# A change to a kernel

A Trainium2 kernel in Tile for eight cores. Each change is traced through the code before it is run; then its result is given, and at the end why.

## The inputs

From the reference program:

~~~python
D_MODEL = 1024
BATCH = 1
SEQ = 1024
DEPTH = 2
N_MIXERS = 2
CHUNK = 64
NORM_EPS = 1e-6
L2_EPS = 1e-6
GLA_HEADS = 4
GLA_KEY = D_MODEL // 2
GLA_VAL = D_MODEL
GLA_DK = GLA_KEY // GLA_HEADS
GLA_DV = GLA_VAL // GLA_HEADS
GLA_RANK = 16
GLA_TAU = 16.0
GLA_IN = 2 * GLA_KEY + 2 * GLA_VAL + GLA_RANK
GDN_HEAD_DIM = 128
GDN_QK_HEADS = D_MODEL // GDN_HEAD_DIM
GDN_V_HEADS = 2 * GDN_QK_HEADS
GDN_KEY = GDN_QK_HEADS * GDN_HEAD_DIM
GDN_VAL = GDN_V_HEADS * GDN_HEAD_DIM
GDN_CONV = 4
GDN_CONV_CH = 2 * GDN_KEY + GDN_VAL
GDN_IN = GDN_CONV_CH + GDN_VAL + 2 * GDN_V_HEADS
D_FF = -(-8 * D_MODEL // (3 * 256)) * 256
kernel_name = 'gla_gated_deltanet_interleaved_hybrid'
_drawn_inputs = setup_float32
def setup_float32(seed: int = 0) -> dict:
    key = jax.random.key(0)
    ks = jax.random.split(key, 20)
    f32 = jnp.float32
    n_gla = (DEPTH + 1) // 2
    n_gdn = DEPTH // 2
    def dense(k, shape, fan_in):
        return jax.random.normal(k, shape, f32) * fan_in ** -0.5
    def gain(k, shape):
        return 1.0 + 0.01 * jax.random.normal(k, shape, f32)
    x = jax.random.normal(ks[0], (BATCH, SEQ, D_MODEL), f32)
    gla_w_in = dense(ks[1], (n_gla, D_MODEL, GLA_IN), D_MODEL)
    gla_w_gate_up = dense(ks[2], (n_gla, GLA_RANK, GLA_KEY), GLA_RANK)
    gla_b_gate = 0.1 * jax.random.normal(ks[3], (n_gla, GLA_KEY), f32)
    gla_norm_w = gain(ks[4], (n_gla, GLA_DV))
    gla_w_out = dense(ks[5], (n_gla, GLA_VAL, D_MODEL), GLA_VAL)
    gdn_w_in = dense(ks[6], (n_gdn, D_MODEL, GDN_IN), D_MODEL)
    gdn_conv_w = dense(ks[7], (n_gdn, GDN_CONV, GDN_CONV_CH), GDN_CONV)
    gdn_a_log = jnp.log(jax.random.uniform(ks[8], (n_gdn, GDN_V_HEADS), f32, 1.0, 16.0))
    dt = jnp.exp(jax.random.uniform(ks[9], (n_gdn, GDN_V_HEADS), f32,
                                    math.log(1e-3), math.log(1e-1)))
    gdn_dt_bias = dt + jnp.log(-jnp.expm1(-dt))
    gdn_norm_w = gain(ks[10], (n_gdn, GDN_HEAD_DIM))
    gdn_w_out = dense(ks[11], (n_gdn, GDN_VAL, D_MODEL), GDN_VAL)
    mix_norm_w = gain(ks[12], (DEPTH, D_MODEL))
    ffn_norm_w = gain(ks[13], (DEPTH, D_MODEL))
    ffn_w_gate_up = dense(ks[14], (DEPTH, D_MODEL, 2 * D_FF), D_MODEL)
    ffn_w_down = dense(ks[15], (DEPTH, D_FF, D_MODEL), D_FF)
    final_norm_w = gain(ks[16], (D_MODEL,))
    return {
        'x': x,
        'gla_w_in': gla_w_in, 'gla_w_gate_up': gla_w_gate_up, 'gla_b_gate': gla_b_gate,
        'gla_norm_w': gla_norm_w, 'gla_w_out': gla_w_out,
        'gdn_w_in': gdn_w_in, 'gdn_conv_w': gdn_conv_w, 'gdn_a_log': gdn_a_log,
        'gdn_dt_bias': gdn_dt_bias, 'gdn_norm_w': gdn_norm_w, 'gdn_w_out': gdn_w_out,
        'mix_norm_w': mix_norm_w, 'ffn_norm_w': ffn_norm_w,
        'ffn_w_gate_up': ffn_w_gate_up, 'ffn_w_down': ffn_w_down,
        'final_norm_w': final_norm_w,
    }
def setup_float32(seed=0):
    import zlib
    import numpy as np
    out = dict(_drawn_inputs(seed))
    spreads = {}
    factors = {'gla_norm_w': 26.989,
     'gdn_norm_w': 63.866,
     'mix_norm_w': 3.57,
     'ffn_norm_w': 19.03,
     'final_norm_w': 32.664}
    for name, (base, spread) in spreads.items():
        noise = np.random.default_rng([zlib.crc32(name.encode()), seed]).standard_normal(out[name].shape)
        drawn = base * np.exp(spread * noise) if base else spread * noise
        out[name] = __import__('jax').numpy.asarray(drawn.astype(out[name].dtype))
    for name, factor in factors.items():
        out[name] = (out[name] * factor).astype(out[name].dtype)
    return out
def setup_inputs():
    return {k: jnp.asarray(v).astype(jnp.bfloat16) for k, v in setup_float32(0).items()}
~~~

## The kernel

This version passes the check below. Parts that the changes do not touch are left out, as marked.

~~~python
from contextlib import ExitStack
import concourse.bass as bass
import concourse.tile as tile
from concourse import mybir
BF = mybir.dt.bfloat16
F32 = mybir.dt.float32
AF = mybir.ActivationFunctionType
OP = mybir.AluOpType
AX = mybir.AxisListType
GROUPS = [list(range(8))]
EPS = 1e-6
NEG = -30000.0
# ... lines 13 to 16 left out
def kernel(tc, ins, outs):
    nc = tc.nc
    out = outs[0]
    PE, V, A, P, SP = nc.tensor, nc.vector, nc.scalar, nc.gpsimd, nc.sync
    pid = nc.partition_id()
    def dbg(name, ap, shape, dt):
        if name in DBG:
            d = nc.dram_tensor("dbg_" + name, shape, dt)
            SP.dma_start(out=d[:], in_=ap)
    def after(inst, on):
        if on is not None:
            tc.add_manual_dep(inst.ins, on.ins.name, mybir.DependencyInfo(
                mybir.DependencyClass.Sync, mybir.DependencyReason.DATA), reason="load order")
    with ExitStack() as st:
        cst = st.enter_context(tc.sbuf_pool(name="cst", bufs=1))
        wp = st.enter_context(tc.sbuf_pool(name="wp", bufs=1))
        act = st.enter_context(tc.sbuf_pool(name="act", bufs=1))
        tmp = st.enter_context(tc.sbuf_pool(name="tmp", bufs=2))
        gst = st.enter_context(ExitStack())
        tmg = gst.enter_context(tc.sbuf_pool(name="tmg", bufs=2))
        ps = st.enter_context(tc.psum_pool(name="ps", bufs=8))
        def psf(name):
            return ps.tile([128, 512], F32, tag="ps", name=name)
# ... lines 40 to 46 stand in the diff
        V.memset(u16[:, 4095:4096], 0.0)
        def wview(name, lo):
            return ins[name][0, :, lo].rearrange("(k p) n -> p k n", p=128)
        def load_rows(dst, src, kt, on=None, step=2):
# ... lines 51 to 102 stand in the diff
                n = 128 if j < 2 else 96
# ... lines 104 to 110 stand in the diff
        V.memset(onesb[:], 1.0)
        zrow = cst.tile([1, 512], BF, name="zrow")
        V.memset(zrow[:], 0.0)
        half = cst.tile([128, 16], F32, name="half")
# ... lines 115 to 119 left out
        ident = cst.tile([128, 128], BF, name="ident")
# ... lines 121 to 123 left out
        up = cst.tile([128, 128], BF, name="up")
# ... lines 125 to 130 left out
        def rsqrt(dst, src, mul, n):
            t = tmp.tile([128, n], F32, name="rsq", tag="rsq", bufs=4)
            V.tensor_scalar(t[:], src, mul, EPS, op0=OP.mult, op1=OP.add)
            P.tensor_tensor(out=dst, in0=t[:], in1=half[:, 0:n], op=OP.pow)
        def rs_rows(dst, rs, n, name):
            pp = psf(name)
            for c in range(n):
                dg = tmp.tile([128, 128], F32, name="dg", tag="dg")
                V.tensor_scalar(dg[:], identf[:], rs[:, c:c + 1], None, op0=OP.mult)
                PE.matmul(pp[:, c * 128:c * 128 + 128], lhsT=ones[:], rhs=dg[:], start=True, stop=True)
            A.activation(dst, pp[:, 0:n * 128], AF.Copy)
        cps = psb("cps")
# ... lines 143 to 189 stand in the diff
            V.tensor_scalar(lm[:, s], gt[:], cols[:, 8:9], 0.0, op0=OP.add, op1=OP.min)
            A.activation(le[:, s], le[:, s], AF.Exp, scale=-1.0)
            A.activation(le[:, s], le[:, s], AF.Ln, bias=1.0)
# ... lines 193 to 209 stand in the diff
        state = {}
        state["f"] = act.tile([128, 128], F32, name="Sf", tag="Sf", bufs=2)
# ... lines 212 to 217 stand in the diff
            d = {}
            Gh = G[:, c0:c0 + 4, :]
            k4 = kf[:, s].rearrange("p (c f) -> p c f", c=4)
            A.activation(ac[:, c0:c0 + 4], G[:, c0:c0 + 4, 127], AF.Exp, scale=sc)
# ... lines 222 to 256 stand in the diff
            sp = psf("sp")
            PE.matmul(sp[:], lhsT=zrow[:, 0:128], rhs=zrow[:], start=True, stop=True)
            for I in range(4):
                n = 32 * (I + 1)
# ... lines 261 to 268 stand in the diff
                PE.matmul(kv[:, c * 128:c * 128 + 128], lhsT=d["kd"][:, c, :], rhs=vt[:, c0 + c, :], start=True, stop=True)
            for c in range(4):
                os = op_[:, c * 128:c * 128 + 128]
                PE.matmul(os, lhsT=sT[:, c, :], rhs=vt[:, c0 + c, :], start=True, stop=False)
                PE.matmul(os, lhsT=d["qg"][:, c * 128:c * 128 + 128], rhs=state["b"][:], start=False, stop=True)
                if c0 + c < 7:
                    Sf2 = act.tile([128, 128], F32, name="Sf", tag="Sf", bufs=2)
                    V.scalar_tensor_tensor(Sf2[:], state["f"][:], ac[:, c0 + c:c0 + c + 1], kv[:, c * 128:c * 128 + 128], op0=OP.mult, op1=OP.add)
                    Sb2 = act.tile([128, 128], BF, name="Sb", tag="Sb", bufs=2)
                    A.activation(Sb2[:], Sf2[:], AF.Copy)
                    state["f"], state["b"] = Sf2, Sb2
            for c in range(4):
# ... lines 281 to 321 stand in the diff
            tp = psb("tp2")
            for k in range(n):
                PE.transpose(tp[:, k * 128:k * 128 + 128], y[:, (b + k) * 128:(b + k) * 128 + 128], ident[:])
            dst = yT[:, b:b + n, :].rearrange("p k f -> p (k f)")
            if eng is A:
# ... lines 327 to 340 stand in the diff
                for k in range(4):
                    PE.transpose(tp[:, k * 128:k * 128 + 128], hw[:, k * 128:k * 128 + 128], ident[:])
                V.tensor_copy(hT[:, nh * 4:nh * 4 + 4, :].rearrange("p k f -> p (k f)"), tp[:, 0:512])
                cc.remote_dma_broadcast_einops(hall[:, nh].rearrange("p r k f -> p r (k f)"), hT[:, nh * 4:nh * 4 + 4, :].rearrange("p k f -> p (k f)"),
                                               remote_sem=cc.sems[nh], repeat="R p f -> S p R f")
                cc.wait_inc(cc.sems[nh], 16, acquire=[hall[:, nh]])
                sq = tmp.tile([128, 512], BF, name="sq2", tag="sq")
                A.activation(sq[:], h[:, s], AF.Square, accum_out=ss[:, nh:nh + 1])
            sst = tmp.tile([128, 1], F32, name="nst", tag="nst")
# ... lines 350 to 363 stand in the diff
            def f(nh):
                pp = psf("po")
                for k in range(kt):
                    PE.matmul(pp[:], lhsT=yT[:, k, :], rhs=w(k, nh), start=k == 0, stop=k == kt - 1)
                return pp
            return f
        hall, rsB = new_hall()
        with ag(hall, rsB) as cc:
# ... lines 372 to 383 left out
            yT = act.tile([128, 8, 128], BF, name="yT", tag="c4a")
            transposed(y, yT, 0, 4, A)
            transposed(y, yT, 4, 4, V)
            h1, hT, rs = stage_out(proj_half(yT, 8, lambda k, nh: wgo[:, k, nh * 512:nh * 512 + 512]), xown, f0w, cc, hall, rsB, "h1")
        dbg("h1", h1[:], [128, 1024], F32)
# ... lines 389 to 409 stand in the diff
                    if j == 0:
                        for hf in range(2):
                            tiles[hf] = (psf("gate"), psf("upp"))
                        for kh in range(2):
                            for hf in range(2):
                                for g in range(2):
                                    mms(tiles[hf][g], n, 352 * g + j * 128, hf, range(kh * 4, kh * 4 + 4))
                        gate_loads(firsts[0])
                    for hf in range(2):
                        if j > 0:
                            tiles[hf] = (psf("gate"), psf("upp"))
                            for g in range(2):
                                mms(tiles[hf][g], n, 352 * g + j * 128, hf, range(8))
                        finish(j, n, hf, *tiles[hf])
                    cc.remote_dma_broadcast_einops(ar[0:n, 3 + j], ar[0:n, j], remote_sem=cc.sems[j], rearrange="R p S f -> S p R f")
                    cc.wait_inc(cc.sems[j], 16, acquire=[ar[0:n, 3 + j]])
            return ar
        def ffn_down(ar, wd):
            pss = [psf("pd0"), psf("pd1")]
            def mm(j, nh):
                n = 128 if j < 2 else 96
                for r in range(8):
                    PE.matmul(pss[nh][:], lhsT=ar[0:n, 3 + j, r, :], rhs=wd[j][0:n, r, nh * 512:nh * 512 + 512],
                              start=j == 0 and r == 0, stop=j == 2 and r == 7)
            def f(nh):
                if nh == 0:
                    for j in range(2):
                        mm(j, 0)
                        mm(j, 1)
                mm(2, nh)
                return pss[nh]
            return f
        wz, wdo = [], []
        def load_A(lst, name, src, on=None):
            w = wp.tile([128, 8, 1024], BF, name=name, tag="wA", bufs=2)
            load_rows(w, src, 8, on=on)
            lst.append(w)
        def loads_f1(on):
            load_down(0, [1, 2], wd0, on)
            global_w["wdn"] = wdn = wp.tile([128, 8, 512], BF, name="wdn", tag="wq8")
            for g in range(4):
                lo = pid * 128 + g * 1024 if g < 2 else pid * 256 + 2048 + (g - 2) * 128
# ... lines 452 to 478 stand in the diff
            mr = tmp.tile([128, 128 // s, s], F32, name=f"mr{l}", tag="dg")
            o_ = ones[:].rearrange("p (b f) -> p b f", f=s)
            if l == 0:
                sel(mr[:], o_, OP.is_ge, s, 1, [[-s, 128 // s], [0, s]])
# ... lines 483 to 485 left out
                sel(mr[:], mr[:], OP.is_ge, 2 * s - 1, -1, [[s, 128 // s], [0, s]])
            V.memset(mr[:].rearrange("p (b two) f -> p b two f", two=2)[:, :, 0 if l == 0 else 1, :], 0.0)
            mf = mr[:].rearrange("p b f -> p (b f)")
            mt = cst.tile([128, 64], BF, name=f"msk{l}")
# ... lines 490 to 495 stand in the diff
                for k in range(8):
                    PE.matmul(pp[:], lhsT=hT[:, k, :], rhs=wz[i][:, k, q * 512:q * 512 + 512], start=k == 0, stop=k == 7)
                A.activation(gz[:, i * 1024 + q * 512:i * 1024 + q * 512 + 512], pp[:], AF.Silu, scale=rs[:])
            sl = gz[:, i * 1024:i * 1024 + 1024].rearrange("p (h f) -> p h f", h=8)
# ... lines 500 to 510 stand in the diff
            for k in range(8):
                m_ = PE.matmul(bap[:, c * 4:c * 4 + 4], lhsT=hall[:, k // 4, c, k % 4, :], rhs=wba[:, k, :], start=k == 0, stop=k == 7)
                gate_mm = gate_mm or m_
# ... lines 514 to 520 stand in the diff
        V.reciprocal(beta[:], beta[:])
        ea = cst.tile([128, 2], F32, name="ea")
        A.activation(ea[:], hsc[:, 0:2], AF.Exp)
        aa = cst.tile([128, 8, 2], F32, name="aa")
        V.tensor_tensor(aa[:], ba[:, :, 2:4], hsc[:, 2:4].unsqueeze(1).to_broadcast([128, 8, 2]), op=OP.add)
# ... lines 526 to 573 left out
        raw = act.tile([128, 4, 1027], BF, name="raw", tag="ar")
        V.memset(raw[:, :, 0:3], 0.0)
        ssqk = cst.tile([128, 8, 2], F32, name="ssqk")
        rqk = cst.tile([128, 8, 2], F32, name="rqk")
        def gdn_proj(hf):
            for i in range(4):
# ... lines 580 to 586 stand in the diff
                for i in range(4):
                    for tap in range(4):
                        PE.matmul(pp[:, i * 128:i * 128 + 128], lhsT=raw[:, i, c * 128 + tap:c * 128 + tap + 128], rhs=diag[:, i * 4 + tap, :], start=tap == 0, stop=tap == 3)
                A.activation(cv[:, c, :, :].rearrange("p i f -> p (i f)"), pp[:], AF.Silu)
# ... lines 591 to 596 left out
        def gdn_mats(c):
# ... lines 598 to 602 left out
            tp = psb("tpq")
# ... lines 604 to 609 left out
            kk = psf("kk")
# ... lines 611 to 628 left out
        def inv_start(q):
# ... lines 630 to 633 left out
            tp = psb("tpi")
# ... lines 635 to 639 left out
        def inv_level(q, l):
# ... lines 641 to 647 left out
            pp = psf("pp2")
# ... lines 649 to 654 left out
            t2 = tmd.tile([128, 2, 4, 64], BF, name="tt", tag="tt", bufs=8)
# ... lines 656 to 690 left out
        S = []
# ... lines 692 to 695 left out
        def gdn_step(c):
            UW, QB = uq["t"][:, 0], uq["t"][:, 1]
            ob = psf("ob")
            for h in range(2):
                m = 2 * c + h
                if c < 7:
                    sp = psf("spd")
# ... lines 703 to 717 left out
        with tc.collective(replica_groups=GROUPS, shared_outs=[oall2[:]], sems=1) as cc:
# ... lines 719 to 737 left out
            cc.remote_dma_broadcast_einops(oall2[:], osd[:], remote_sem=cc.sems[0], rearrange="R p S f -> S p R f")
            cc.wait_inc(cc.sems[0], 16, acquire=[oall2[:]])
# ... lines 740 to 742 left out
        wd1 = []
        load_down(1, [0], wd1)
        hall, rsB = new_hall()
        with ag(hall, rsB) as cc:
# ... lines 747 to 754 left out
            h3, hT, rs = stage_out(proj_half(yT, 16, lambda k, nh: wdo[k // 8][:, k % 8, nh * 512:nh * 512 + 512]), h2, f1w, cc, hall, rsB, "h3")
        dbg("h3", h3[:], [128, 1024], F32)
        ar = ffn_up(hall, rsB, ffn_w1, lambda on: load_down(1, [1, 2], wd1, on))
        onw = load_bc("onw", ins["final_norm_w"][:].unsqueeze(0), 1024)
        fin = act.tile([128, 2, 8, 512], BF, name="fin", tag="hall")
        with tc.collective(replica_groups=GROUPS, shared_outs=[fin[:, 0], fin[:, 1]], sems=2) as cc:
            h4 = act.tile([128, 1024], F32, name="h4", tag="h", bufs=2)
            ss = tmp.tile([128, 2], F32, name="nss", tag="nss")
            down = ffn_down(ar, wd1)
# ... lines 764 to 780 stand in the diff
            SP.dma_start(out=out[0].rearrange("(r p) f -> p r f", p=128)[:, :, nh * 512:nh * 512 + 512], in_=fin[:, nh])
~~~

## The check

Each version is built for the chip and then run in the instruction-level simulator with its race detector on. The run must end, and the outputs must be finite and agree with the reference within bounds. A version can fail by a data race, a semaphore race, a deadlock, NaN or inf, wrong values, a read of memory that it has not written, or a refusal by the build. The simulator fills memory that was never written with NaN and refuses most reads of bytes that still belong to an earlier tile. Tile gives a tile its slot at its first write; tiles of one tag take their slots in the order in which the code first writes them, while other ready work may be reordered; a deadlock over slots is found when the kernel is built. The race detector takes semaphore waits and drains, with what follows from them, as order. Queue order serves between TensorE's matmuls and transposes, except in the row-tile case below; on another engine it does not order a compute instruction's write after an earlier compute instruction's read, whatever the distance. It also counts as data races, when nothing orders them, two engines on one PSUM bank and 32-partition quadrant, reads included; two matmuls from different row tiles of one tiling mode into one bank and quadrant; and two Pool instructions in which different Q7 cores both read or both write the same 16 partitions, the cores being counted from each operand's start partition. A wait on an engine's compute instruction covers its earlier compute instructions. Most reads of SBUF or PSUM bytes last written under another tensor's name are refused, padding included.

## Change 1, to the kernel above

~~~diff
--- before.py
+++ after.py
@@ -40,7 +40,6 @@
         def psb(name):
             return ps.tile([128, 1024], BF, tag="ps", name=name)
         ar0 = act.tile([128, 6, 8, 128], BF, name="ar0", tag="ar")
-        x16 = wp.tile([128, 8, 1024], BF, name="x16", tag="wd0")
         g16 = wp.tile([128, 4096], F32, name="g16", tag="wd1")
         u16 = wp.tile([128, 4096], F32, name="u16", tag="wd2")
         V.memset(g16[:, 4095:4096], 0.0)
@@ -51,52 +50,34 @@
             for k in range(0, kt, step):
                 after(SP.dma_start(out=dst[:, k:k + step], in_=src[:, k:k + step]), on)
         hd = pid // 2
-        for t in range(4):
-            SP.dma_start(out=x16[:, t, :], in_=ins["x"][0, t * 128:(t + 1) * 128, :])
+        xown = act.tile([128, 1024], BF, name="xown", tag="d2a")
+        SP.dma_start(out=xown[:], in_=ins["x"][0, bass.ds(pid * 128, 128), :])
         rows = cst.tile([32, 128], BF, name="rows")
         V.memset(rows[:], 0.0)
-        SP.dma_start(out=rows[0:8, :], in_=ins["mix_norm_w"][0, :].rearrange("(k p) -> k p", p=128))
-        SP.dma_start(out=rows[8:9, :], in_=ins["gla_b_gate"][:, :])
+        A.dma_start(out=rows[0:8, :], in_=ins["mix_norm_w"][0, :].rearrange("(k p) -> k p", p=128))
+        A.dma_start(out=rows[8:9, :], in_=ins["gla_b_gate"][:, :])
+        wqkv = wp.tile([128, 8, 512], BF, name="wqkv", tag="wq8")
+        SP.dma_start(out=wqkv[:, :, 0:128], in_=wview("gla_w_in", bass.ds(hd * 128, 128)))
+        SP.dma_start(out=wqkv[:, :, 128:256], in_=wview("gla_w_in", bass.ds(hd * 128 + 512, 128)))
         wgl = wp.tile([128, 8, 32], BF, name="wgl")
         V.memset(wgl[:], 0.0)
         SP.dma_start(out=wgl[:, :, 0:16], in_=wview("gla_w_in", slice(3072, 3088)))
         wgu = wp.tile([128, 128], BF, name="wgu")
         V.memset(wgu[:], 0.0)
         for g in range(4):
-            SP.dma_start(out=wgu[32 * g:32 * g + 16, :], in_=ins["gla_w_gate_up"][0, :, :])
-        wqkv = wp.tile([128, 8, 512], BF, name="wqkv", tag="wq8")
-        SP.dma_start(out=wqkv[:, :, 0:128], in_=wview("gla_w_in", bass.ds(hd * 128, 128)))
-        SP.dma_start(out=wqkv[:, :, 128:256], in_=wview("gla_w_in", bass.ds(hd * 128 + 512, 128)))
+            A.dma_start(out=wgu[32 * g:32 * g + 16, :], in_=ins["gla_w_gate_up"][0, :, :])
         SP.dma_start(out=wqkv[:, :, 256:384], in_=wview("gla_w_in", bass.ds(pid * 128 + 1024, 128)))
-        for t in range(4, 8):
-            SP.dma_start(out=x16[:, t, :], in_=ins["x"][0, t * 128:(t + 1) * 128, :])
-        xown = act.tile([128, 1024], BF, name="xown", tag="d2a")
-        SP.dma_start(out=xown[:], in_=ins["x"][0, bass.ds(pid * 128, 128), :])
-        def load_bc(name, ap, n):
-            t = cst.tile([128, n], BF, name=name, tag="bc" if n == 1024 else name, bufs=2 if n == 1024 else 1)
-            SP.dma_start(out=t[:], in_=ap.to_broadcast([128, n]))
-            return t
-        m0w = load_bc("m0w", ins["mix_norm_w"][0:1, :], 1024)
-        gnw = load_bc("gnw", ins["gla_norm_w"][0:1, :], 256)
-        f0w = load_bc("f0w", ins["ffn_norm_w"][0:1, :], 1024)
-        wr = wp.tile([128, 8, 1024], BF, name="wr", tag="wA", bufs=2)
-        load_rows(wr, wview("gla_w_in", slice(2048, 3072)), 8)
-        wgo = wp.tile([128, 8, 1024], BF, name="wgo", tag="wA", bufs=2)
-        load_rows(wgo, ins["gla_w_out"][0, :, :].rearrange("(k p) n -> p k n", p=128), 8)
         for g in range(4):
             lo = pid * 128 + g * 1024 if g < 2 else pid * 256 + 2048 + (g - 2) * 128
-            SP.dma_start(out=rows[12 + 4 * g:16 + 4 * g, :], in_=ins["gdn_conv_w"][0, :, bass.ds(lo, 128)])
-        wba = wp.tile([128, 8, 4], BF, name="wba")
-        for g in range(2):
-            SP.dma_start(out=wba[:, :, 2 * g:2 * g + 2], in_=wview("gdn_w_in", bass.ds(pid * 2 + 6144 + 16 * g, 2)))
-        hsc = cst.tile([128, 4], BF, name="hsc")
-        SP.dma_start(out=hsc[:, 0:2], in_=ins["gdn_a_log"][0:1, bass.ds(pid * 2, 2)].to_broadcast([128, 2]))
-        SP.dma_start(out=hsc[:, 2:4], in_=ins["gdn_dt_bias"][0:1, bass.ds(pid * 2, 2)].to_broadcast([128, 2]))
-        dnw = load_bc("dnw", ins["gdn_norm_w"][0:1, :], 128)
-        def load_gu(i):
+            A.dma_start(out=rows[12 + 4 * g:16 + 4 * g, :], in_=ins["gdn_conv_w"][0, :, bass.ds(lo, 128)])
+        def load_bc(name, ap, n, on=None):
+            t = cst.tile([128, n], BF, name=name, tag="bc" if n == 1024 else name, bufs=2 if n == 1024 else 1)
+            after(SP.dma_start(out=t[:], in_=ap.to_broadcast([128, n])), on)
+            return t
+        def load_gu(i, on=None):
             wg = wp.tile([128, 8, 704], BF, name=f"wffn{i}", tag="wffn")
             for g in range(2):
-                load_rows(wg[:, :, 352 * g:352 * g + 352], ins["ffn_w_gate_up"][i, :, bass.ds(pid * 352 + 2816 * g, 352)].rearrange("(k p) n -> p k n", p=128), 8, step=4)
+                load_rows(wg[:, :, 352 * g:352 * g + 352], ins["ffn_w_gate_up"][i, :, bass.ds(pid * 352 + 2816 * g, 352)].rearrange("(k p) n -> p k n", p=128), 8, on=on, step=4)
             return wg
         def load_down(i, js, wd, on=None):
             for j in js:
@@ -104,7 +85,6 @@
                 w = wp.tile([128, 8, 1024], BF, name=f"wd{i}_{j}", tag=f"wd{j}")
                 load_rows(w[0:n], ins["ffn_w_down"][i, :, :].rearrange("(c r) n -> r c n", r=352)[j * 128:j * 128 + n], 8, on=on)
                 wd.append(w)
-        ffn_w0 = load_gu(0)
         ones = cst.tile([128, 128], F32, name="ones")
         V.memset(ones[:], 1.0)
         onesb = cst.tile([128, 128], BF, name="onesb")
@@ -143,47 +123,69 @@
         PE.transpose(cps[:, 0:9], rows[0:9, :], ident[0:9, 0:9])
         cols = cst.tile([128, 9], F32, name="cols")
         V.tensor_copy(cols[:], cps[:, 0:9])
+        A.preload_act_table_set("natural_log_exp_and_others")
         hnT = act.tile([128, 2, 8, 4, 128], BF, name="hnT", tag="hall")
-        rs1 = cst.tile([128, 8], F32, name="rs1")
-        ss1 = cst.tile([128, 8], F32, name="ss1")
+        hT0 = act.tile([128, 8, 128], BF, name="hT0", tag="hT")
+        rso = cst.tile([128, 1], F32, name="rso")
+        sso = cst.tile([128, 3], F32, name="sso")
+        wsrc = cst.tile([128, 512], BF, name="wsrc")
+        V.memset(wsrc[:], 0.0)
+        def warm(n, src):
+            wps = psf("wps")
+            m = None
+            for i in range(n):
+                m = PE.matmul(wps[:], lhsT=src, rhs=wsrc[:], start=True, stop=True)
+            return m
+        with tc.collective(replica_groups=GROUPS, shared_outs=[hnT[:, 0], hnT[:, 1]], sems=2) as cc:
+            sq = tmp.tile([128, 1024], BF, name="sq", tag="sq")
+            A.activation(sq[:, 0:512], xown[:, 0:512], AF.Square, accum_out=sso[:, 0:1])
+            V.scalar_tensor_tensor(sq[:, 512:1024], xown[:, 512:1024], 1.0, xown[:, 512:1024], op0=OP.mult, op1=OP.mult, accum_out=sso[:, 1:2])
+            V.tensor_tensor(sso[:, 2:3], sso[:, 0:1], sso[:, 1:2], op=OP.add)
+            rsqrt(rso[:], sso[:, 2:3], 1.0 / 1024, 1)
+            for nh in range(2):
+                s = slice(nh * 512, nh * 512 + 512)
+                hw = tmp.tile([128, 512], BF, name="hw", tag="hw")
+                V.tensor_scalar(hw[:], xown[:, s], rso[:], None, op0=OP.mult)
+                tp = psb("tp")
+                for k in range(4):
+                    PE.transpose(tp[:, k * 128:k * 128 + 128], hw[:, k * 128:k * 128 + 128], ident[:])
+                dst = hT0[:, nh * 4:nh * 4 + 4, :]
+                V.tensor_tensor(dst, tp[:, 0:512].rearrange("p (k f) -> p k f", k=4), cols[:, nh * 4:nh * 4 + 4].unsqueeze(2).to_broadcast([128, 4, 128]), op=OP.mult)
+                cc.remote_dma_broadcast_einops(hnT[:, nh].rearrange("p r k f -> p r (k f)"), dst.rearrange("p k f -> p (k f)"),
+                                               remote_sem=cc.sems[nh], repeat="R p f -> S p R f")
+                cc.wait_inc(cc.sems[nh], 16, acquire=[hnT[:, nh]])
+            warm(14, hT0[:, 7, :])
         lm, le = g16[:, 0:1024], g16[:, 1024:2048]
         G = g16[:, 2048:3072].rearrange("p (c f) -> p c f", c=8)
-        rsB0 = g16[:, 3072:4096]
-        qf, kf = u16[:, 0:1024], u16[:, 1024:2048]
+        qf, kf = u16[:, 0:512].bitcast(BF), u16[:, 512:1024].bitcast(BF)
         glT = ar0[:, 0].rearrange("p c f -> p (c f)")
         vt = ar0[:, 1]
         sc = 1.0 / 16.0
         qb_ = cst.tile([128, 1], F32, name="qb_")
         V.memset(qb_[:], -0.5 * 4.852030263919617)
-        def gla_proj(hf):
+        def rhs(k, hf):
+            return hnT[:, k // 4, hf * 4:hf * 4 + 4, k % 4, :]
+        qkp = {}
+        def gla_qk(ks):
+            first = None
+            for hf in range(2):
+                for i in range(2):
+                    if ks[0] == 0:
+                        qkp[hf, i] = psf("pp")
+                    for k in ks:
+                        m = PE.matmul(qkp[hf, i][:], lhsT=wqkv[:, k, i * 128:i * 128 + 128], rhs=rhs(k, hf), start=k == 0, stop=k == 7)
+                        first = first or m
+            return first
+        def gla_gate(hf):
             s = slice(hf * 512, hf * 512 + 512)
-            for t in range(hf * 4, hf * 4 + 4):
-                sq = tmp.tile([128, 1024], BF, name="sq", tag="sq")
-                A.activation(sq[:], x16[:, t, :], AF.Square, accum_out=ss1[:, t:t + 1])
-            for k2 in range(4):
-                tp = psb("tp")
-                for kk in range(2):
-                    for t in range(4):
-                        PE.transpose(tp[:, kk * 512 + t * 128:kk * 512 + t * 128 + 128],
-                                     x16[:, hf * 4 + t, (k2 * 2 + kk) * 128:(k2 * 2 + kk) * 128 + 128], ident[:])
-                for kk in range(2):
-                    k = k2 * 2 + kk
-                    src = tp[:, kk * 512:(kk + 1) * 512].rearrange("p (t f) -> p t f", t=4)
-                    dst = hnT[:, k // 4, hf * 4:hf * 4 + 4, k % 4, :]
-                    if kk == 0 or k2 == 3:
-                        V.tensor_scalar(dst, src, cols[:, k:k + 1], None, op0=OP.mult)
-                    else:
-                        A.activation(dst, src, AF.Copy, scale=cols[:, k:k + 1])
-            rsqrt(rs1[:, hf * 4:hf * 4 + 4], ss1[:, hf * 4:hf * 4 + 4], 1.0 / 1024, 4)
-            rs_rows(rsB0[:, s], rs1[:, hf * 4:hf * 4 + 4], 4, "rsp")
-            def rhs(k):
-                return hnT[:, k // 4, hf * 4:hf * 4 + 4, k % 4, :]
             gp = psf("gp")
             for kk in range(2):
                 for g in range(4):
-                    PE.matmul(gp[32 * g:32 * g + 32, :], lhsT=wgl[:, g * 2 + kk, :], rhs=rhs(g * 2 + kk), start=kk == 0, stop=kk == 1,
+                    PE.matmul(gp[32 * g:32 * g + 32, :], lhsT=wgl[:, g * 2 + kk, :], rhs=rhs(g * 2 + kk, hf), start=kk == 0, stop=kk == 1,
                               tile_position=(0, 32 * g), skip_group_check=True)
-            V.tensor_tensor(glT[:, s], gp[:], rsB0[:, s], op=OP.mult)
+            A.activation(glT[:, s], gp[:], AF.Copy)
+        def gla_decay(hf):
+            s = slice(hf * 512, hf * 512 + 512)
             gt = psf("gt")
             PE.matmul(gt[:], lhsT=wgu[:], rhs=glT[:, s], start=True, stop=True)
             A.activation(le[:, s], gt[:], AF.Abs, bias=cols[:, 8:9])
@@ -193,17 +195,16 @@
             for c in range(hf * 4, hf * 4 + 4):
                 cs = slice(c * 128, c * 128 + 128)
                 V.tensor_tensor_scan(G[:, c, :], lm[:, cs], le[:, cs], 0.0, op0=OP.add, op1=OP.subtract)
-            for i, dst in enumerate((qf, kf)):
-                pp = psf("pp")
-                for k in range(8):
-                    PE.matmul(pp[:], lhsT=wqkv[:, k, i * 128:i * 128 + 128], rhs=rhs(k), start=k == 0, stop=k == 7)
-                V.tensor_tensor(dst[:, s], pp[:], rsB0[:, s], op=OP.mult)
+        def gla_evac(hf):
+            s = slice(hf * 512, hf * 512 + 512)
+            A.activation(qf[:, s], qkp[hf, 0][:], AF.Copy)
+            V.tensor_copy(kf[:, s], qkp[hf, 1][:])
+        def gla_v(hf):
             pp = psf("ppv")
             for t in range(4):
                 for k in range(8):
                     PE.matmul(pp[:, t * 128:t * 128 + 128], lhsT=hnT[:, k // 4, hf * 4 + t, k % 4, :], rhs=wqkv[:, k, 256:384], start=k == 0, stop=k == 7)
-            V.tensor_tensor(vt[:, hf * 4:hf * 4 + 4, :], pp[:].rearrange("p (t f) -> p t f", t=4),
-                            rs1[:, hf * 4:hf * 4 + 4].unsqueeze(2).to_broadcast([128, 4, 128]), op=OP.mult)
+            V.tensor_copy(vt[:, hf * 4:hf * 4 + 4, :], pp[:].rearrange("p (t f) -> p t f", t=4))
         osf = act.tile([128, 8, 65], F32, name="osf", tag="osf")
         osb = osf[:].bitcast(BF)
         ac = cst.tile([128, 8], F32, name="ac")
@@ -212,6 +213,9 @@
         state["b"] = act.tile([128, 128], BF, name="Sb", tag="Sb", bufs=2)
         V.memset(state["f"][:], 0.0)
         V.memset(state["b"][:], 0.0)
+        def uview(i, hf):
+            lo = 1024 + i * 512 + hf * 256
+            return u16[:, lo:lo + 256].bitcast(BF)
         def gla_prep(hf):
             c0 = hf * 4
             s = slice(c0 * 128, c0 * 128 + 512)
@@ -222,35 +226,35 @@
             G4 = Gh.rearrange("p c (b f) -> p (c b) f", f=32)
             dq = tmg.tile([128, 16, 32], F32, name="dq", tag="d512")
             V.tensor_tensor(dq[:], G4, G4[:, :, 15:16].to_broadcast([128, 16, 32]), op=OP.subtract)
-            eq = tmg.tile([128, 512], F32, name="eq", tag="e512")
+            eq = tmg.tile([128, 512], BF, name="eq", tag="e512", bufs=3)
             A.activation(eq[:], dq[:].rearrange("p a b -> p (a b)"), AF.Exp, scale=sc, bias=qb_[:])
-            d["q1"] = tmg.tile([128, 512], BF, name="q1")
-            V.tensor_tensor(d["q1"][:], qf[:, s], eq[:], op=OP.mult)
+            d["q1"] = uview(0, hf)
+            V.tensor_tensor(d["q1"], qf[:, s], eq[:], op=OP.mult)
             d["k"] = []
             for I in range(4):
                 n = 32 * (I + 1)
                 dki = tmg.tile([128, 4, n], F32, name=f"dki{I}", tag="d512")
                 (P if I == 2 else V).tensor_tensor(out=dki[:], in0=Gh[:, :, 32 * I + 15:32 * I + 16].to_broadcast([128, 4, n]), in1=Gh[:, :, 0:n], op=OP.subtract)
-                eki = tmg.tile([128, 4, n], F32, name=f"eki{I}", tag="e512")
+                eki = tmg.tile([128, 4, n], BF, name=f"eki{I}", tag="e512", bufs=3)
                 A.activation(eki[:], dki[:], AF.Exp, scale=sc)
-                kti = tmg.tile([128, 4, n], BF, name=f"kti{I}", bufs=1)
+                kti = tmg.tile([128, 4, n], BF, name=f"kti{I}")
                 V.tensor_tensor(kti[:], k4[:, :, 0:n], eki[:], op=OP.mult)
                 d["k"].append(kti)
             dk = tmg.tile([128, 4, 128], F32, name="dk", tag="d512")
             P.tensor_tensor(out=dk[:], in0=Gh[:, :, 127:128].to_broadcast([128, 4, 128]), in1=Gh, op=OP.subtract)
-            ek = tmg.tile([128, 4, 128], F32, name="ek", tag="e512")
+            ek = tmg.tile([128, 4, 128], BF, name="ek", tag="e512", bufs=3)
             A.activation(ek[:], dk[:], AF.Exp, scale=sc)
-            kdT = tmg.tile([128, 4, 128], BF, name="kdT", bufs=1)
-            V.tensor_tensor(kdT[:], k4, ek[:], op=OP.mult)
-            eg = tmg.tile([128, 512], F32, name="eg", tag="e512")
+            kdT = uview(1, hf).rearrange("p (c f) -> p c f", c=4)
+            V.tensor_tensor(kdT, k4, ek[:], op=OP.mult)
+            eg = tmg.tile([128, 512], BF, name="eg", tag="e512", bufs=3)
             A.activation(eg[:], Gh.rearrange("p c f -> p (c f)"), AF.Exp, scale=sc, bias=qb_[:])
-            d["qg"] = tmg.tile([128, 512], BF, name="qg")
-            V.tensor_tensor(d["qg"][:], qf[:, s], eg[:], op=OP.mult)
+            d["qg"] = uview(2, hf)
+            V.tensor_tensor(d["qg"], qf[:, s], eg[:], op=OP.mult)
             kp = psb("kp")
             for c in range(4):
                 PE.transpose(kp[:, c * 128:c * 128 + 128], kdT[:, c, :], ident[:])
-            d["kd"] = tmg.tile([128, 4, 128], BF, name="kd", bufs=1)
-            A.activation(d["kd"][:].rearrange("p c f -> p (c f)"), kp[:, 0:512], AF.Copy)
+            d["kd"] = uview(3, hf).rearrange("p (c f) -> p c f", c=4)
+            A.activation(uview(3, hf), kp[:, 0:512], AF.Copy)
             return d
         def gla_scan(hf, d):
             c0 = hf * 4
@@ -261,8 +265,8 @@
                 for c in range(4):
                     cs = slice(c * 128 + 32 * I, c * 128 + 32 * I + 32)
                     PE.matmul(sp[0:n, cs], lhsT=d["k"][I][:, c, :], rhs=d["q1"][:, cs], start=False, stop=True, skip_group_check=True)
-            sT = tmg.tile([128, 4, 128], BF, name="sT")
-            V.tensor_tensor(sT[:], sp[:].rearrange("p (c f) -> p c f", c=4), up[:].unsqueeze(1).to_broadcast([128, 4, 128]), op=OP.mult)
+            sT = uview(4, hf).rearrange("p (c f) -> p c f", c=4)
+            V.tensor_tensor(sT, sp[:].rearrange("p (c f) -> p c f", c=4), up[:].unsqueeze(1).to_broadcast([128, 4, 128]), op=OP.mult)
             op_ = psf("op")
             kv = psf("kv")
             for c in range(4):
@@ -281,41 +285,49 @@
                 jk = tmg.tile([128, 128], BF, name="jk")
                 A.activation(jk[:], op_[:, c * 128:c * 128 + 128], AF.Square, accum_out=osf[:, c0 + c, 64:65])
             V.tensor_copy(osb[:, c0:c0 + 4, 0:128], op_[:].rearrange("p (c f) -> p c f", c=4))
-        def own_T(src, w, hT):
-            hw = tmp.tile([128, 1024], BF, name="hw0", tag="sq")
-            V.tensor_tensor(hw[:], src[:], w[:], op=OP.mult)
-            tp = psb("tpo")
-            for k in range(8):
-                PE.transpose(tp[:, k * 128:k * 128 + 128], hw[:, k * 128:k * 128 + 128], ident[:])
-            V.tensor_copy(hT[:].rearrange("p k f -> p (k f)"), tp[:])
         oallf = act.tile([128, 8, 65], F32, name="oallf", tag="oallf")
         with tc.collective(replica_groups=GROUPS, shared_outs=[oallf[:]], sems=1) as cc:
-            gla_proj(0)
+            qk0 = gla_qk(range(4))
+            gla_gate(0)
+            gla_gate(1)
+            gla_decay(0)
+            gla_decay(1)
+            gla_qk(range(4, 8))
+            gla_evac(0)
+            gla_v(0)
+            gla_evac(1)
+            gla_v(1)
             d0 = gla_prep(0)
-            gla_proj(1)
+            d1 = gla_prep(1)
             gla_scan(0, d0)
-            d1 = gla_prep(1)
             gla_scan(1, d1)
             inc = cc.remote_dma_broadcast_einops(oallf[:], osf[:], remote_sem=cc.sems[0], rearrange="R p S f -> S p R f")
             cc.wait_inc(cc.sems[0], inc, acquire=[oallf[:]])
         dbg("gla_o", osb[:, :, 0:128], [128, 8, 128], BF)
-        hT0 = act.tile([128, 8, 128], BF, name="hT0", tag="hT")
-        own_T(xown, m0w, hT0)
-        rso = cst.tile([128, 1], F32, name="rso")
-        sso = cst.tile([128, 1], F32, name="sso")
-        sq = tmp.tile([128, 1024], BF, name="sq", tag="sq")
-        A.activation(sq[:], xown[:], AF.Square, accum_out=sso[:])
-        rsqrt(rso[:], sso[:], 1.0 / 1024, 1)
+        gnw = load_bc("gnw", ins["gla_norm_w"][0:1, :], 256)
+        f0w = load_bc("f0w", ins["ffn_norm_w"][0:1, :], 1024)
+        wr = wp.tile([128, 8, 1024], BF, name="wr", tag="wA", bufs=2)
+        load_rows(wr, wview("gla_w_in", slice(2048, 3072)), 8, on=qk0)
+        wgo = wp.tile([128, 8, 1024], BF, name="wgo", tag="wA", bufs=2)
+        load_rows(wgo, ins["gla_w_out"][0, :, :].rearrange("(k p) n -> p k n", p=128), 8, on=qk0)
+        wba = wp.tile([128, 8, 4], BF, name="wba")
+        for g in range(2):
+            after(SP.dma_start(out=wba[:, :, 2 * g:2 * g + 2], in_=wview("gdn_w_in", bass.ds(pid * 2 + 6144 + 16 * g, 2))), qk0)
+        hsc = cst.tile([128, 4], BF, name="hsc")
+        SP.dma_start(out=hsc[:, 0:2], in_=ins["gdn_a_log"][0:1, bass.ds(pid * 2, 2)].to_broadcast([128, 2]))
+        SP.dma_start(out=hsc[:, 2:4], in_=ins["gdn_dt_bias"][0:1, bass.ds(pid * 2, 2)].to_broadcast([128, 2]))
+        dnw = load_bc("dnw", ins["gdn_norm_w"][0:1, :], 128)
+        ffn_w0 = load_gu(0, qk0)
+        wd0 = []
+        load_down(0, [0], wd0, qk0)
         gr = act.tile([128, 1024], F32, name="gr", tag="c4c")
         for nh in range(2):
             pp = psf("ppr")
             for k in range(8):
                 PE.matmul(pp[:], lhsT=hT0[:, k, :], rhs=wr[:, k, nh * 512:nh * 512 + 512], start=k == 0, stop=k == 7)
-            A.activation(gr[:, nh * 512:nh * 512 + 512], pp[:], AF.Silu, scale=rso[:])
+            A.activation(gr[:, nh * 512:nh * 512 + 512], pp[:], AF.Silu)
         V.tensor_tensor(gr[:].rearrange("p (h f) -> p h f", h=4), gr[:].rearrange("p (h f) -> p h f", h=4),
                         gnw[:].unsqueeze(1).to_broadcast([128, 4, 256]), op=OP.mult)
-        wd0 = []
-        load_down(0, [0], wd0)
         gst.close()
         tmd = st.enter_context(tc.sbuf_pool(name="tmd", bufs=2, reuse_waits="tile"))
         def transposed(y, yT, b, n, eng):
@@ -327,14 +339,17 @@
                 A.activation(dst, tp[:, 0:n * 128], AF.Copy)
             else:
                 V.tensor_copy(dst, tp[:, 0:n * 128])
-        def stage_out(parts, prev, w, cc, hall, rsb_all, name):
+        def stage_out(parts, prev, w, cc, hall, rsb_all, name, scale=None):
             h = act.tile([128, 1024], F32, name=name, tag="h", bufs=2)
             hT = act.tile([128, 8, 128], BF, name="hT", tag="hT")
             ss = tmp.tile([128, 2], F32, name="nss", tag="nss")
             for nh in range(2):
                 s = slice(nh * 512, nh * 512 + 512)
                 pp = parts(nh)
-                V.tensor_tensor(h[:, s], pp[:], prev[:, s], op=OP.add)
+                if scale is None:
+                    V.tensor_tensor(h[:, s], pp[:], prev[:, s], op=OP.add)
+                else:
+                    V.scalar_tensor_tensor(h[:, s], pp[:], scale[:], prev[:, s], op0=OP.mult, op1=OP.add)
                 hw = tmp.tile([128, 512], BF, name="hw", tag="hw")
                 V.tensor_tensor(hw[:], h[:, s], w[:, s], op=OP.mult)
                 tp = psb("tp3")
@@ -350,14 +365,15 @@
             V.tensor_tensor(sst[:], ss[:, 0:1], ss[:, 1:2], op=OP.add)
             rs = act.tile([128, 1], F32, name="nrs", tag="nrs", bufs=2)
             rsqrt(rs[:], sst[:], 1.0 / 1024, 1)
-            rsb = tmp.tile([128, 128], F32, name="rsb", tag="rsb")
-            rs_rows(rsb[:], rs, 1, "rsp1")
+            rsb = tmp.tile([128, 129], F32, name="rsb", tag="rsb")
+            rs_rows(rsb[:, 0:128], rs, 1, "rsp1")
+            V.tensor_copy(rsb[:, 128:129], rs[:])
             cc.remote_dma_broadcast_einops(rsb_all[:], rsb[:], remote_sem=cc.sems[2], repeat="R p f -> S p R f")
             cc.wait_inc(cc.sems[2], 16, acquire=[rsb_all[:]])
             return h, hT, rs
         def new_hall():
             return (act.tile([128, 2, 8, 4, 128], BF, name="hall", tag="hall"),
-                    act.tile([128, 8, 128], F32, name="rsB", tag="rsB"))
+                    act.tile([128, 8, 129], F32, name="rsB", tag="rsB"))
         def ag(hall, rsb):
             return tc.collective(replica_groups=GROUPS, shared_outs=[hall[:, 0], hall[:, 1], rsb[:]], sems=3)
         def proj_half(yT, kt, w):
@@ -389,21 +405,17 @@
         def ffn_up(hall, rsB, wg, gate_loads):
             ar = act.tile([128, 6, 8, 128], BF, name="ar", tag="ar")
             firsts = []
-            t1p = act.tile([128, 2, 512], F32, name="t1p", tag="c4a")
-            t2p = act.tile([128, 2, 512], F32, name="t2p", tag="c4b")
+            t1p = act.tile([128, 2, 4, 128], F32, name="t1p", tag="c4a")
             with tc.collective(replica_groups=GROUPS, shared_outs=[ar[:, 3], ar[:, 4], ar[0:96, 5]], sems=3) as cc:
                 def mms(pp, n, col, hf, ks):
                     for k in ks:
                         m = PE.matmul(pp[0:n, :], lhsT=wg[:, k, col:col + n], rhs=hall[:, k // 4, hf * 4:hf * 4 + 4, k % 4, :], start=k == 0, stop=k == 7)
                         firsts.append(m)
                 def finish(j, n, hf, gp, upp):
-                    rb = rsB[0:n, hf * 4:hf * 4 + 4, :].rearrange("p a f -> p (a f)")
-                    t1 = t1p[:, hf]
-                    V.tensor_tensor(t1[0:n], gp[0:n, :], rb, op=OP.mult)
-                    A.activation(t1[0:n], t1[0:n], AF.Silu)
-                    t2 = t2p[:, hf]
-                    V.tensor_tensor(t2[0:n], t1[0:n], rb, op=OP.mult)
-                    V.tensor_tensor(ar[0:n, j, hf * 4:hf * 4 + 4, :].rearrange("p a f -> p (a f)"), upp[0:n, :], t2[0:n], op=OP.mult)
+                    t1 = t1p[0:n, hf]
+                    V.tensor_tensor(t1, gp[0:n, :].rearrange("p (a f) -> p a f", a=4), rsB[0:n, hf * 4:hf * 4 + 4, 0:128], op=OP.mult)
+                    A.activation(t1, t1, AF.Silu)
+                    V.tensor_tensor(ar[0:n, j, hf * 4:hf * 4 + 4, :], upp[0:n, :].rearrange("p (a f) -> p a f", a=4), t1, op=OP.mult)
                 for j in range(3):
                     n = 128 if j < 2 else 96
                     tiles = {}
@@ -452,27 +464,13 @@
                 after(SP.dma_start(out=wdn[:, :, g * 128:(g + 1) * 128], in_=wview("gdn_w_in", bass.ds(lo, 128))), on)
             load_A(wz, "wz0", wview("gdn_w_in", slice(4096, 5120)), on)
         global_w = {}
-        ar = ffn_up(hall, rsB, ffn_w0, loads_f1)
-        m1w = load_bc("m1w", ins["mix_norm_w"][1:2, :], 1024)
-        f1w = load_bc("f1w", ins["ffn_norm_w"][1:2, :], 1024)
-        wdn = global_w["wdn"]
-        hall, rsB = new_hall()
-        with ag(hall, rsB) as cc:
-            h2, hT, rs = stage_out(ffn_down(ar, wd0), h1, m1w, cc, hall, rsB, "h2")
-        dbg("h2", h2[:], [128, 1024], F32)
-        rc = wp.tile([128, 8192], BF, name="rc", tag="wd0")
-        t16 = wp.tile([128, 8192], BF, name="t16", tag="wd1")
-        va = wp.tile([128, 2, 16, 256], BF, name="va", tag="wd2")
-        V.memset(rc[:, 0:1], 0.0)
-        V.memset(t16[:, 0:1], 0.0)
-        V.memset(va[:, 0, 0, 0:1], 0.0)
         cps2 = psb("cps2")
         PE.transpose(cps2[:, 0:32], rows[:], ident[0:32, 0:32])
         ccol = cst.tile([128, 16], F32, name="ccol")
         V.tensor_copy(ccol[:], cps2[:, 12:28])
         diag = cst.tile([128, 16, 128], BF, name="diag")
         for g in range(16):
-            P.tensor_scalar(diag[:, g, :], ident[:], ccol[:, g:g + 1], None, op0=OP.mult)
+            V.tensor_scalar(diag[:, g, :], ident[:], ccol[:, g:g + 1], None, op0=OP.mult)
         msk = []
         for l in range(6):
             s = 1 << l
@@ -490,6 +488,20 @@
             V.tensor_copy(mt[0:64, :], mf[0:64, 0:64])
             V.tensor_copy(mt[64:128, :], mf[64:128, 64:128])
             msk.append(mt)
+        ar = ffn_up(hall, rsB, ffn_w0, loads_f1)
+        m1w = load_bc("m1w", ins["mix_norm_w"][1:2, :], 1024)
+        f1w = load_bc("f1w", ins["ffn_norm_w"][1:2, :], 1024)
+        wdn = global_w["wdn"]
+        hall, rsB = new_hall()
+        with ag(hall, rsB) as cc:
+            h2, hT, rs = stage_out(ffn_down(ar, wd0), h1, m1w, cc, hall, rsB, "h2", scale=rs)
+        dbg("h2", h2[:], [128, 1024], F32)
+        rc = wp.tile([128, 8192], BF, name="rc", tag="wd0")
+        t16 = wp.tile([128, 8192], BF, name="t16", tag="wd1")
+        va = wp.tile([128, 2, 16, 256], BF, name="va", tag="wd2")
+        V.memset(rc[:, 0:1], 0.0)
+        V.memset(t16[:, 0:1], 0.0)
+        V.memset(va[:, 0, 0, 0:1], 0.0)
         def zproj(i):
             for q in range(2):
                 pp = psf("ppz")
@@ -500,11 +512,7 @@
             P.tensor_tensor(out=sl, in0=sl, in1=dnw[:].unsqueeze(1).to_broadcast([128, 8, 128]), op=OP.mult)
         gz = act.tile([128, 2048], BF, name="gz", tag="c4c")
         zproj(0)
-        rcp = psf("rcp")
-        for c in range(8):
-            PE.matmul(rcp[:, c:c + 1], lhsT=rsB[0:1, c, :], rhs=ones[0:1, 0:1], start=True, stop=True)
-        rsc = cst.tile([128, 8], F32, name="rsc")
-        V.tensor_copy(rsc[:], rcp[:, 0:8])
+        rsc = rsB[:, :, 128]
         bap = psf("bap")
         gate_mm = None
         for c in range(8):
@@ -514,7 +522,7 @@
         load_A(wz, "wz1", wview("gdn_w_in", slice(5120, 6144)), gate_mm)
         ffn_w1 = load_gu(1)
         ba = cst.tile([128, 8, 4], F32, name="ba")
-        V.tensor_tensor(ba[:], bap[:, 0:32].rearrange("p (c f) -> p c f", c=8), rsc[:].unsqueeze(2).to_broadcast([128, 8, 4]), op=OP.mult)
+        V.tensor_tensor(ba[:], bap[:, 0:32].rearrange("p (c f) -> p c f", c=8), rsc.unsqueeze(2).to_broadcast([128, 8, 4]), op=OP.mult)
         beta = cst.tile([128, 8, 2], F32, name="beta")
         A.activation(beta[:], ba[:, :, 0:2], AF.Exp, scale=-1.0)
         V.tensor_scalar(beta[:], beta[:], 1.0, None, op0=OP.add)
@@ -580,7 +588,7 @@
                 pp = psf("ppd")
                 for k in range(8):
                     PE.matmul(pp[:], lhsT=wdn[:, k, i * 128:i * 128 + 128], rhs=hall[:, k // 4, hf * 4:hf * 4 + 4, k % 4, :], start=k == 0, stop=k == 7)
-                V.tensor_tensor(raw[:, i, 3 + hf * 512:3 + hf * 512 + 512], pp[:], rsB[:, hf * 4:hf * 4 + 4, :].rearrange("p a f -> p (a f)"), op=OP.mult)
+                V.tensor_tensor(raw[:, i, 3 + hf * 512:3 + hf * 512 + 512].rearrange("p (a f) -> p a f", a=4), pp[:].rearrange("p (a f) -> p a f", a=4), rsB[:, hf * 4:hf * 4 + 4, 0:128], op=OP.mult)
         def gdn_conv(hf):
             for c in range(hf * 4, hf * 4 + 4):
                 pp = psf("ppc")
@@ -764,17 +772,17 @@
             for nh in range(2):
                 s = slice(nh * 512, nh * 512 + 512)
                 pp = down(nh)
-                V.tensor_tensor(h4[:, s], pp[:], h3[:, s], op=OP.add)
+                V.scalar_tensor_tensor(h4[:, s], pp[:], rs[:], h3[:, s], op0=OP.mult, op1=OP.add)
                 sq = tmp.tile([128, 512], BF, name="sq2", tag="sq")
                 A.activation(sq[:], h4[:, s], AF.Square, accum_out=ss[:, nh:nh + 1])
             sst = tmp.tile([128, 1], F32, name="nst", tag="nst")
             V.tensor_tensor(sst[:], ss[:, 0:1], ss[:, 1:2], op=OP.add)
-            rs = act.tile([128, 1], F32, name="nrs", tag="nrs", bufs=2)
-            rsqrt(rs[:], sst[:], 1.0 / 1024, 1)
+            rsf = act.tile([128, 1], F32, name="nrs", tag="nrs", bufs=2)
+            rsqrt(rsf[:], sst[:], 1.0 / 1024, 1)
             yo = tmd.tile([128, 1024], BF, name="yo", tag="gy", bufs=1)
             for nh in range(2):
                 s = slice(nh * 512, nh * 512 + 512)
-                V.scalar_tensor_tensor(yo[:, s], h4[:, s], rs[:], onw[:, s], op0=OP.mult, op1=OP.mult)
+                V.scalar_tensor_tensor(yo[:, s], h4[:, s], rsf[:], onw[:, s], op0=OP.mult, op1=OP.mult)
                 cc.remote_dma_broadcast_einops(fin[:, nh], yo[:, s], remote_sem=cc.sems[nh], repeat="R p f -> S p R f")
                 cc.wait_inc(cc.sems[nh], 16, acquire=[fin[:, nh]])
         for nh in range(2):
~~~

### Trace

1. Diff, in order.
   - x16 (tag wd0) goes. xown (d2a) loads first. rows and wgu load from `A.dma_start`.
   - wr, wgo, wba, hsc, dnw, gnw, f0w and ffn_w0 load later, some behind `qk0`. m0w goes.
   - An activation-table preload is added, with hT0 (tag hT), rso, sso, wsrc, warm-up matmuls in `wps`, and a collective with 2 semaphores filling hnT (tag hall).
   - gla_proj splits into qk, gate, decay, evac and v. qf and kf become bf16 slices of u16. Four `qkp` banks stay open.
   - gla_prep and gla_scan: q1, kdT, qg, kd and sT become `uview` slices. The e512 tiles become bf16 with bufs=3, and kti gets two slots.
   - own_T goes. The gr Silu loses its scale.
   - stage_out gains `scale`. rsb and rsB grow to 129 columns. ffn_up drops t2p and the second rb factor.
   - cps2, ccol, diag and the masks move ahead of ffn_up, and diag goes to VectorE.
   - rsc becomes `rsB[:, :, 128]`. raw takes a 3-D product. h4 uses rs, and rsf is new.

2. Start-up. `rows` is zeroed by V, then written on rows 0–8 and 12–27 by Activation DMAs. cps reads rows 0–8, and cps2 later reads all 32. These are ordinary tile accesses, so Tile waits for the DMAs. The Trainium skill, in the DMA page, allows plain DMAs from ACT as HWDGE, with no cast; these are bf16 to bf16. wgu is zeroed first, so its gap rows hold zero.

3. Sum of squares. A squares columns 0:512 into `sso[:, 0:1]`. V computes (x*1.0)*x on 512:1024 with `accum_out=sso[:, 1:2]`. Does that accumulator add, or combine with op1=mult? The printed code has no other such use, and the Trainium skill does not settle which reduction this builder call takes. An added sum gives the mean square that rsqrt expects; a product would give wrong values. Nothing printed points to the product, so this stays a residual risk. The two `sq` halves are disjoint. The add reads sso[:,0:1] and sso[:,1:2], both starting in quadrant 0.

4. The gathered input. For nh=0, hw = xown[:,0:512]*rso. Four transposes fill tp columns 0:512. dst = hT0[:,0:4,:] gets tp times cols[:,0:4], broadcast to [128,4,128]: channel (k,p) meets mix_norm_w[k*128+p]. nh=1 uses cols 4:8. tp is the only PSUM input. The broadcast goes to hnT[:, nh], viewed as [128,8,512], and the wait is for 16 with acquire, exactly the form of stage_out on hall. Core r's 128 tokens land at r, so `hnT[:, k // 4, hf*4:hf*4+4, k % 4, :]` picks channel tile k and tokens hf*512 onward. hnT is the first tile of its tag, so no older reader on a peer can be hit. The next hall takes the slot after gla_v(1), before which all hnT reads lie.

5. Is the rms factor applied once? hT0 carries rso and the gain. So gp, qk and v need no rsB0 or rs1, and gr needs no `scale=rso`. Each dropped factor has its replacement in hw.

6. PSUM slots. cps, two tp and wps come before the four pp tiles. wps is overwritten 14 times by one TensorE queue and never read. `wsrc` is memset and lhsT is hT0[:,7,:]. With qkp holding four banks, gp0, gp1, gt0 and gt1 need at most four more, and all were released by A or V reads. Could ppv wait on an open qkp? Before gla_v(0) the code has `gla_qk(range(4, 8))` and gla_evac(0), so two qkp banks free up by then; gp and gt banks are free too. No cycle. Each qkp group has k=0 start and k=7 stop, alone in its bank, so another bank's start cannot clear its bits.

7. gla_gate touches k=0..7, which needs both hnT halves; both waits precede it. wgl lhsT is [128,32] in column tile 32g, so all 128 rows of gp are written before A copies them to glT. Column tiles sit in different quadrants and share one row tile, so the row-tile conflict does not arise.

8. u16 as storage. It has 4096 fp32 columns. qf takes fp32 columns 0:512 (1024 bf16) and kf 512:1024. uview starts at 1024 + 512i + 256hf: i=0,hf=0 gives 1024:1280; i=2,hf=1 gives 2304:2560; i=4,hf=1 gives 3328:3584. All are disjoint and clear of column 4095, the memset cell. Every view is fully written before it is read: q1 by V, kdT by V, qg by V, kd by A, sT by V. u16 is released before wd0_2 takes tag wd2, since loads_f1 comes after the scans.

9. With both preps ahead of both scans, d0 and d1 must live together. kti0..3 have bufs=2 now, one per half; q1, qg and kd differ by hf. e512 has three slots, all short-lived within one prep: each tile is written by Exp and read by the next product. d512 has two slots with the same short life. No slot is needed by a tile whose reader comes after a later writer. bf16 exponents keep fp32's range; the products were already rounded to bf16, so there is one extra rounding of q, k and each exponential.

10. Loads behind qk0. `qk0` is the first matmul of gla_qk, which depends on hnT but not on wr, wgo, ffn_w0 or wd0. wA takes wr, then wgo, then wz0 behind ffn_up's first matmul. wd0 is now taken first by load_down, so nothing holds it. bc has f0w, m1w, f1w and onw on two slots; m1w needs none of the old m0w. hT: hT0's last reader is ppr, before stage_out's hT in code. No cycle.

11. FFN algebra. The old product was silu(g*r)*r*u. Now ar = silu(g*r)*u, and r is per token. ffn_down gives rows of the core's own tokens, so pp*rs with rs [128,1] restores it. For h2, the argument is rs from the h1 call, evaluated before rebinding. For h4, `rs` is h3's return, and rsf no longer shadows it. nrs with bufs=2: h1, h2, h3, rsf alternate. h3's takes h1's slot after the h2 update, and rsf takes h2's slot, whose visible reader is zproj. The left-out lines hold the zproj(1) call, but that order is unchanged.

12. rsB with 129 columns. A fills rsb 0:128, V fills column 128, then both are broadcast. rsB[p, r, 128] is core r's rs for token p, which is what the removed one-row matmuls produced in rsc. `rsc.unsqueeze(2)` broadcasts [128,8] to [128,8,4]. ffn_up and raw use 0:128 with a=4, f=128, and shapes agree on both sides. An odd row length is already used by the 65-column osf broadcast.

13. t1p is [128,2,4,128], and `t1p[0:n, hf]` is [n,4,128]; for j=2, n=96 on gp, rsB, t1 and upp alike. One PSUM input per VectorE instruction. diag on VectorE reads ident with an fp32 [128,1] scalar, written by the earlier ccol copy. cps2 reads rows loaded long before. The masks use the dg tag as before and are only moved.

14. Space. wsrc adds 1024 bytes; rsB adds 32 and two rsb slots 64. tmg loses kd, kdT, q1, qg and sT (8 KiB) and 1 KiB of e512, and gains 2560 bytes of kti. Growth is about 1 KiB in cst; the sum is not made here.

15. Weighing. No race, slot cycle or unwritten read was found. The riskiest access is the remote write into hnT, closed by `cc.wait_inc(cc.sems[nh], 16, acquire=[hnT[:, nh]])`. The residue is the VectorE `accum_out` semantics in step 3 and the preload call, whose builder behaviour is not printed. The forecast is a pass.

Verdict before the run: it passes the check (chance of passing: 77 in 100).

### Result

The version passed the check.

## Why change 1 passed

A near version deadlocked:

~~~text
concourse.bass_interp.DeadlockException: Deadlock detected!
Tile f1w_966 (needed by I-967, InstDMACopy from kernel.py::75) is waiting for a slot of tag 'bc' of pool 'cst' (bufs=2); all of that tag's slots are held by f0w_597, m1w_964.
Tile rc_1066 (needed by I-1069, InstMemset from kernel.py::499) is waiting for a slot of tag 'wd0' of pool 'wp' (bufs=1); all of that tag's slots are held by wd0_0_622.
Tile kti0_442 (needed by I-443, InstTensorTensor from kernel.py::238) is waiting for a slot of tag 'kti0' (without tag= or offset=, a tile's tag is its name) of pool 'tmg' (bufs=1); all of that tag's slots are held by kti0_394.
[cut]
~~~

From that version to this one (the hunks that bear on the fault; 3 others are left out):

~~~diff
--- before.py
+++ after.py
@@ -235,5 +238,5 @@
                 eki = tmg.tile([128, 4, n], BF, name=f"eki{I}", tag="e512", bufs=3)
                 A.activation(eki[:], dki[:], AF.Exp, scale=sc)
-                kti = tmg.tile([128, 4, n], BF, name=f"kti{I}", bufs=1)
+                kti = tmg.tile([128, 4, n], BF, name=f"kti{I}")
                 V.tensor_tensor(kti[:], k4[:, :, 0:n], eki[:], op=OP.mult)
                 d["k"].append(kti)
@@ -242,15 +245,15 @@
             ek = tmg.tile([128, 4, 128], BF, name="ek", tag="e512", bufs=3)
             A.activation(ek[:], dk[:], AF.Exp, scale=sc)
-            kdT = tmg.tile([128, 4, 128], BF, name="kdT", bufs=1)
-            V.tensor_tensor(kdT[:], k4, ek[:], op=OP.mult)
+            kdT = uview(1, hf).rearrange("p (c f) -> p c f", c=4)
+            V.tensor_tensor(kdT, k4, ek[:], op=OP.mult)
             eg = tmg.tile([128, 512], BF, name="eg", tag="e512", bufs=3)
             A.activation(eg[:], Gh.rearrange("p c f -> p (c f)"), AF.Exp, scale=sc, bias=qb_[:])
-            d["qg"] = tmg.tile([128, 512], BF, name="qg")
-            V.tensor_tensor(d["qg"][:], qf[:, s], eg[:], op=OP.mult)
+            d["qg"] = uview(2, hf)
+            V.tensor_tensor(d["qg"], qf[:, s], eg[:], op=OP.mult)
             kp = psb("kp")
             for c in range(4):
                 PE.transpose(kp[:, c * 128:c * 128 + 128], kdT[:, c, :], ident[:])
-            d["kd"] = tmg.tile([128, 4, 128], BF, name="kd", bufs=1)
-            A.activation(d["kd"][:].rearrange("p c f -> p (c f)"), kp[:, 0:512], AF.Copy)
+            d["kd"] = uview(3, hf).rearrange("p (c f) -> p c f", c=4)
+            A.activation(uview(3, hf), kp[:, 0:512], AF.Copy)
             return d
         def gla_scan(hf, d):
~~~

The riskiest change is running `d1 = gla_prep(1)` before `gla_scan(0, d0)`: both halves' score keys must then live together, because only gla_scan reads them. The line that keeps it right is `kti = tmg.tile([128, 4, n], BF, name=f"kti{I}")`, which takes the pool's `bufs=2`.

With `bufs=1` the message shows kti0_442 (needed by I-443) waiting for a slot held by kti0_394, the other half's tile, since only gla_prep takes that tag, once per call. The cycle, traced in the code and not printed in full: kti0_394 is freed only by matmuls in gla_scan(0), whose `sp` has tag ps. Tiles of one tag are first written in code order, so `sp` must follow gla_prep(1)'s `kp`. That kp reads kdT, which needs `ek`, an e512 tile coming after the eki tiles. Those eki slots are not released while the kti products cannot be written, so kp never comes.

The bc and wd0 lines are likely consequences: the readers of f0w_597 and wd0_0_622 come later.

The `bufs=1` on kdT and kd went too. kdT is freed by gla_prep(0)'s own transposes, and kd(1) is written after kp(1), so neither alone appears to close this cycle (not run). The slot-order rule is the checker's stated one, and the message confirms a deadlock over slots, which by the notes is found when the kernel is built.

On a chip. No chip run of this version is shown, and a pass in the simulator leaves that open.

The trace in hindsight. The forecast was right. Step 9 decided it: "kti0..3 have bufs=2 now, one per half" is the line that the near version lacks, though the step did not trace why one slot would cycle through e512 and ps. Recounted, its neighbours hold: uview(4, 1) is 1024 + 2048 + 256 = 3328 to 3584, and the second kti slots cost 256 + 512 + 768 + 1024 = 2560 bytes.

The pass settles step 3's doubt, since a multiplied accumulator would have given a wrong norm, and shows that the build accepts the preload call. Step 11 placed the zproj(1) call in left-out lines, an inference.

To carry over. When a change issues a second producer stage before the first one's consumer, give every tile that only the consumer frees a slot per stage, and check whether the consumer's own tiles queue behind the second stage in a shared tag.
